# A change to a kernel

A Trainium2 kernel in raw Bass. Each change is traced through the code before it is run; then its result is given, and at the end why.

## The inputs

From the reference program:

~~~python
D_MODEL = 1024
BATCH = 1
SEQ = 256
DEPTH = 2
CTX_LEN = 256
GRID_W = 64
EPS = 1e-6
SSM_WIDTH = 512
SSM_GROUP = 16
SSM_GROUPS = SSM_WIDTH // SSM_GROUP
SSM_STATE = 64
DT_MIN = 0.001
DT_MAX = 0.1
RET_WIDTH = 512
RET_HEADS = 4
RET_HEAD_DIM = RET_WIDTH // RET_HEADS
RET_CHUNK = 128
ROPE_BASE = 10000.0
PEER_HEADS = 8
PEER_NKEYS = 128
PEER_EXPERTS = PEER_NKEYS * PEER_NKEYS
PEER_DKEY = 128
PEER_TOPK = 16
PEER_BLOCK = 128
IN_COLS = SSM_WIDTH + 4 * RET_WIDTH + 2 * D_MODEL
IN_SPLITS = (SSM_WIDTH, SSM_WIDTH + RET_WIDTH, SSM_WIDTH + 2 * RET_WIDTH,
             SSM_WIDTH + 3 * RET_WIDTH, SSM_WIDTH + 4 * RET_WIDTH,
             SSM_WIDTH + 4 * RET_WIDTH + D_MODEL)
kernel_name = "hybrid_s5_retention_peer_diffusion_trunk"
~~~

The reference program's inputs, by name, type and shape:

~~~text
x: float32 [1, 256, 1024]
c: float32 [1, 1024]
ctx: float32 [1, 256, 1024]
c_ctx: float32 [1024]
w_mod: float32 [2, 1024, 6144]
b_mod: float32 [2, 6144]
norm1_g: float32 [2, 1024]
norm2_g: float32 [2, 1024]
w_in: float32 [2, 1024, 4608]
ssm_B_re: float32 [2, 32, 64, 16]
ssm_B_im: float32 [2, 32, 64, 16]
ssm_C_re: float32 [2, 32, 16, 64]
ssm_C_im: float32 [2, 32, 16, 64]
ssm_D: float32 [2, 512]
ssm_lam_re_f: float32 [2, 32, 64]
ssm_lam_im_f: float32 [2, 32, 64]
ssm_log_dt_f: float32 [2, 32]
ssm_lam_re_b: float32 [2, 32, 64]
ssm_lam_im_b: float32 [2, 32, 64]
ssm_log_dt_b: float32 [2, 32]
w_ssm_glu: float32 [2, 512, 2048]
ret_decay_f: float32 [2, 4]
ret_decay_b: float32 [2, 4]
w_ret_up: float32 [2, 512, 1024]
w_out: float32 [2, 1024, 1024]
peer_w_q: float32 [2, 1024, 1024]
peer_sub_keys: float32 [2, 8, 2, 128, 64]
peer_u: float32 [2, 16384, 1024]
peer_v: float32 [2, 16384, 1024]
final_norm_g: float32 [1024]
~~~

## The kernel

This version passes the check below. Parts that the changes do not touch are left out, as marked.

~~~python
import math
from contextlib import ExitStack
import concourse.bass as bass
import numpy as np
from concourse import mybir
P = 128
DM = 1024
KD = DM // P
CTX, SEQ = 256, 256
TL = CTX + SEQ
DEPTH = 2
SSM = 512
NT = 16
CT = SSM // P
RH = 4
GRID_W = 64
EPS = 1e-6
NH, NK, TOPK = 8, 128, 16
# ... lines 19 to 25 stand in the diff
MOD_UNITS = 24
FRONT_UNITS = 6
DIST_UNIT = 1
S5_ITER = 4
MERGE_UNITS, OUT_UNITS, WQ_UNITS = 8, 4, 4
F32 = mybir.dt.float32
F32R = mybir.dt.float32r
BF16 = mybir.dt.bfloat16
# ... lines 34 to 41 left out
C_PAIR = 693
C_N = 757
# ... lines 44 to 81 left out
def dense_tokens(l):
    return DENSE if l < DEPTH - 1 else 192
# ... lines 84 to 126 left out
class Chain:
    def __init__(self, eng, sem):
        self.eng, self.sem, self.n, self.extra = eng, sem, 0, None
# ... lines 130 to 137 left out
    def loop(self, i, per):
        self.start, self.per, self.extra = self.n, per, i * per
# ... lines 140 to 142 left out
def build_program(nc, a, until=None):
    stages = STAGES if until is None else STAGES[:until]
    ctx = ExitStack()
    with ctx:
        def sb(name, shape, dt=F32, on=ctx):
            return on.enter_context(nc.sbuf_tensor(name, shape, dt))
        def sem(name):
            return ctx.enter_context(nc.semaphore(name))
# ... lines 151 to 159 left out
        ehi = sb("ehi", [P, 4, DM], F32R)
        cst = sb("cst", [P, C_N])
# ... lines 162 to 208 left out
        mrow0 = sb("mrow0", [P, 2 * DM], on=sub)
# ... lines 210 to 214 left out
        sb("rows_space", [P, 3 * DM], on=sub)
# ... lines 216 to 235 left out
        mrowL = sb("mrowL", [P, 3 * DM], on=late)
# ... lines 237 to 268 left out
        peer = ExitStack()
        first = ExitStack()
        h2a = sb("h2a", [P, KD, 2, DENSE], F32R, on=first)
        lend = ExitStack()
        idxA = sb("idxA", [P, 3, DENSE], on=lend)
        lend.close()
        yg2 = sb("yg2", [P, DM], on=first)
        ga2 = sb("ga2", [P, NK // SLOTS], on=first)
        first.close()
        first = ExitStack()
        h2b = sb("h2b", [P, KD, 2, 192], F32R, on=first)
        idxB = sb("idxB", [P, 3, 192], on=first)
        actB = sb("actB", [P, 2, 192], on=first)
# ... lines 282 to 288 stand in the diff
        gidx2 = sb("gidx2", [P, NK // SLOTS], U32, on=peer)
        gval2 = sb("gval2", [P, NK // SLOTS], on=peer)
        over = ExitStack()
        spill = sb("spill", [P, 2, NK - NEAR, 8], on=over)
        over.close()
        over = ExitStack()
        h2x = sb("h2x", [P, DM], on=over)
        actA = sb("actA", [P, 2, DENSE], on=over)
        whA = sb("whA", [P, 2, DENSE], F32R, on=over)
        lend = ExitStack()
        zeros = sb("zeros", [P, P], on=lend)
        lend.close()
# ... lines 301 to 312 stand in the diff
        over = ExitStack()
        sq2 = sb("sq2", [P, KD, 256], on=over)
        rs2 = sb("rs2", [P, 256], on=over)
        h2T = sb("h2T", [P, KD, 256], on=over)
        mrow1 = sb("mrow1", [P, 6 * DM], on=over)
        qrT = sb("qrT", [P, NH, 256], on=over)
        keys = sb("keys", [P, NH, 256], on=over)
        sc = sb("sc", [P, 2, NH * 2, NK], on=over)
# ... lines 321 to 338 left out
        over = ExitStack()
        yout = sb("yout", [P, 3, DM], on=over)
        sq3 = sb("sq3", [P, KD, 256], on=over)
        over.close()
        over = ExitStack()
        fout = sb("fout", [P, KD, 256], on=over)
        over.close()
        peer.close()
        ps = ctx.enter_context(nc.psum_tensor("ps", [P, 8, 512], F32))
# ... lines 348 to 385 left out
        hot_eq, hot_times, hot_pool, iota_ready = sem("hot_eq"), sem("hot_times"), sem("hot_pool"), sem("iota_ready")
# ... lines 387 to 390 left out
        gidx_ready, dot_ready, gw_ready, acc_done = sem("gidx_ready"), sem("dot_ready"), sem("gw_ready"), sem("acc_done")
        acc_zero = sem("acc_zero")
        zero_ready = sem("zero_ready")
        lo_ready, fwh_ready, fwl_ready, swh_ready, swl_ready = (
            sem("lo_ready"), sem("fwh_ready"), sem("fwl_ready"), sem("swh_ready"), sem("swl_ready"))
        h_rebuilt, x_again = sem("h_rebuilt"), sem("x_again")
        nat_ready, nat_low = sem("nat_ready"), sem("nat_low")
# ... lines 398 to 405 stand in the diff
        hL = pj[:, 0:KD, 0:CTX]
        iota = cst[:, C_IOTA:C_IOTA + P]
        eps = cst[:, C_EPS:C_EPS + 1]
        def sp_(k):
            return s5p[:, k, :] if k < 6 else s5w[:, k - 6, :]
        def bc_part(l, i, n, s=slice(0, P)):
            if l:
# ... lines 413 to 459 left out
        def _(sp):
            sp.dma_start(cst[:, :], a["consts"]).then_inc(const_in, 16)
# ... lines 462 to 472 left out
            def stream(u, src, count):
# ... lines 474 to 477 left out
                with sp.Fori(0, turns_) as i:
                    for k in range(RING):
                        load(u + head + k, src[bass.ds(i * RING + (head + k), 1)].rearrange("o p n -> (o p) n"), i, RING)
            def load_in(l, k, i=None):
                e, n = BASE[("experts", l, 0)] + k, units_before(("experts", l, 0)) + k - RING
                if i is not None:
                    sp.wait_ge(a_ready, i * RING + (n + 1))
                    src = a["experts"][l, bass.ds(i * RING + k, 1)].rearrange("o p n -> (o p) n")
# ... lines 486 to 491 left out
                sp.dma_start(ring[:, e % RING, 0:DM], src[:, 0:DM]).then_inc(u_in[e % RING], 16)
            def load_out(l, k, i=None):
                e = BASE[("experts", l, 0)] + k
                sp.wait_ge(used[e % RING], e // RING if i is None else i + e // RING)
                src = a["experts"][l, k] if i is None else a["experts"][l, bass.ds(i * RING + k, 1)].rearrange("o p n -> (o p) n")
                sp.dma_start(ring[:, e % RING, DM:2 * DM], src[:, DM:2 * DM]).then_inc(unit_in[e % RING], 16)
# ... lines 498 to 512 left out
            for st in stages:
# ... lines 514 to 580 left out
                elif kind == "gates" and l < DEPTH - 1:
                    gb = groups_before(st)
                    sp.wait_ge(gidx_ready, 1)
                    for s in range(SLOTS):
                        to, of = slice(MORE * s, MORE * (s + 1)), slice(NK // SLOTS * s, NK // SLOTS * (s + 1))
                        sp.dma_start(gidx2[to, :], placei[P - MORE:P, 0, of]).then_inc(more_in, 16)
                        sp.dma_start(gval2[to, :], pick[P - MORE:P, 0, 2, of]).then_inc(more_in, 16)
                    experts_begin(l)
                    with sp.Fori(0, dense_tokens(l) // 16) as i:
                        for b in range(2):
                            count(sp, gate_ready, i * 4 + (gb + 2 * b + 2))
                            sp.dma_start(a["gate_scratch"][bass.ds(i * 2 + b, 1)].rearrange("o p n t -> (o p) n t"),
# ... lines 593 to 615 left out
        def _(pool):
            def gather(l, k):
                at = NK - gathers(l) + k
                pool.indirect_dma_start(gbuf[:, k % 2, :], None, a[f"expert_rows{l}"],
                                        bass.IndirectOffsetOnAxis(gidx[:, at:at + 1], 0)).then_inc(gather_in[k % 2], 16)
            for st in stages:
# ... lines 622 to 633 left out
                elif kind == "gates":
# ... lines 635 to 642 left out
                    for k in range(2):
                        gather(l, k)
                    pool.wait_ge(x_held, 16 * (l + 1))
                    for n in range(dense_tokens(l) // 4):
                        k = 4 * n + 3
                        count(pool, gate_ps, gb + n - 3)
                        pool.tensor_scalar(hot[:, n % 4, 1, 3, :], iota, idxT[:, 1, k:k + 1], idxT[:, 2, k:k + 1],
# ... lines 650 to 667 stand in the diff
                    pool.dma_start(xT[:, lo_, :], a["x_scratch"][:, lo_, :]).then_inc(x_low_back, 16)
                    pool.wait_ge(y_ready, l + 1)
                    pool.dma_start(xT[:, up_, mine], a["x_scratch"][:, up_, mine]).then_inc(x_half_back, 16)
                    pool.dma_start(xT[:, up_, other], a["x_scratch"][:, up_, other]).then_inc(x_back, 16)
                elif kind == "front" and l:
                    pool.wait_ge(nat_low, l + 1)
                    pool.wait_ge(proj_out, 18 * l + 3)
                    pool.tensor_tensor(hL, hHi[:, :, CTX:TL].bitcast(F32), hLo1[:, :, CTX:TL].bitcast(F32),
                                       ALU.add).then_inc(h_rebuilt, 1)
# ... lines 677 to 680 left out
        def _(pe):
            pe.wait_ge(const_in, 48)
            def mm(out, w, x, start, stop, **k):
                return pe.matmul(out, w, x, start=start, stop=stop, **k)
            def norm_mean(st, sqb, w):
                n = norms_before(st)
                for k in range(KD):
                    pe.wait_ge(sq_ready, KD * n + k + 1)
                    last = mm(ps[:, mean_bank(st), 0:w], cst[:, C_ONES_D:C_ONES_D + P], sqb[:, k, :], k == 0, k == KD - 1)
# ... lines 690 to 703 left out
            def mod_columns(l, s0, s1, row, bank, begin=0):
                count(pe, mod_row, l * MOD_UNITS + MOD_UNITS // 6 * s1)
                for c in range(s0 * KD, s1 * KD):
                    at = (c - begin * KD) * P
                    last = mm(ps[:, bank, 2 * c:2 * c + 2], row[:, at:at + P], cst[:, C_SEL:C_SEL + 2], True, True)
                last.then_inc(mod_col, 1)
            for st in stages:
# ... lines 711 to 779 left out
                elif kind == "s5":
# ... lines 781 to 783 left out
                    def chunks(i):
                        n = 4 * l + i
                        pe.wait_ge(ys_ready, max(n - 1, 0))
                        for g in range(8):
                            for h_ in range(2):
                                rows = unat[:, 8 * i + g, :, :].rearrange("p r c -> p (r c)")
                                last = mm(ps[HALF * (1 - h_):HALF * (1 - h_) + HALF, 7, NC * g:NC * g + NC], rows,
# ... lines 791 to 801 left out
                    def taps(i):
# ... lines 803 to 806 left out
                        for g2 in range(2):
                            for pos, at, w, kern in ((0, 16, 112, B_BRE), (7, 128, 16, B_RE), (8, 0, 112, B_FRE)):
                                for c in range(2):
                                    for j in range(4):
# ... lines 811 to 813 left out
                                        last = mm(ps[32 * j:32 * j + 32, 6, o:o + w], b_, kernels[c][:, g, at:at + w],
# ... lines 815 to 876 left out
                    def rotated():
                        pe.wait_ge(s_taken, 4 * (l + 1))
                        pe.wait_ge(proj_out, 18 * l + FRONT_UNITS + 2)
                        for j, src in enumerate((qT, kT)):
                            if j:
                                pe.wait_ge(ys_ready, 4 * (l + 1))
                            for hd in range(RH):
                                last = mm(ps[:, 4 + 2 * j + hd // 2, (hd % 2) * 256:(hd % 2) * 256 + 256],
                                          cst[:, C_PERM:C_PERM + P], src[:, hd, CTX:TL], True, True)
# ... lines 886 to 916 left out
                elif kind == "ret":
# ... lines 918 to 950 left out
                    def means(half):
                        pe.wait_ge(osq_ready, 2 * l + half + 1)
                        for j in range(2 * blocks):
                            hd, t = 2 * half + j // blocks, lo + (j % blocks) * P
                            last = mm(ps[0:8, 3 + 3 * half, 0:P], cst[:, C_STRIP + 7 - j:C_STRIP + 15 - j], osq[:, hd, t:t + P],
# ... lines 956 to 1014 left out
                elif kind == "route":
# ... lines 1016 to 1072 left out
                    if not h or l == DEPTH - 1:
# ... lines 1074 to 1076 left out
                        last.then_inc(rows_ps, 1)
                    if st == ("route", 0, 0):
# ... lines 1079 to 1081 left out
                        last.then_inc(more_ps, 1)
# ... lines 1083 to 1100 left out
                elif kind == "experts":
# ... lines 1102 to 1114 left out
                    def up(k, i):
                        v = u + k
                        pe.wait_ge(ulo_ready, i * RING + (ub + k + 1))
                        hi, lo_ = ehi[:, k % 2, :], elo[:, v % RING, 0:DM]
# ... lines 1119 to 1125 left out
                    def down(k, i, end=False):
# ... lines 1127 to 1129 left out
                        hi, lo_ = ehi[:, 2 + k % 2, :], elo[:, v % RING, DM:2 * DM]
# ... lines 1131 to 1146 left out
                    up(0, 0)
                    with pe.Fori(0, NK // RING - 1) as i:
                        for k in range(RING):
                            up(k + 1, i)
                            down(k, i)
                    for k in range(RING):
                        if k < RING - 1:
# ... lines 1154 to 1163 stand in the diff
                        pair = cst[:, C_PAIR:C_PAIR + 64]
                        for d in range(KD):
                            s_, o = slice(d * P, (d + 1) * P), ps[:, 4 + d // 2, (d % 2) * 256:(d % 2) * 256 + 256]
                            pe.transpose(o[:, 0:P], yout[:, 0, s_], ident)
                            mm(o[:, P:P + 64], yout[:, 1, s_], pair, True, True)
                            last = mm(o[:, P + 64:256], yg[:, s_], pair, True, True)
                            if d % 2:
# ... lines 1171 to 1179 left out
        def _(act):
            own = Chain(act, act_own)
# ... lines 1182 to 1225 left out
            def mod_rows(u, row, first, n, bank):
                with act.Fori(0, n // RING) as i:
                    for k in range(RING):
                        unit_used(act, u + k, i, RING)
                        act.activation(row[:, bass.ds(i * (256 * RING) + 256 * (first + k), 256)],
# ... lines 1231 to 1238 left out
            for st in stages:
                kind, l, h = st
                u = BASE[st]
                if kind == "mod":
                    own.link(act.activation(par[:, N_C:N_C + 16], par[:, N_C:N_C + 16], ACT.Silu))
                    filled(cond0, 1)
                    squares(("norm1", 0, 0), hT, 0, TL)
                    own.link(act.activation(lg[:, :], par[:, N_DEC:N_DEC + 16], ACT.Exp))
                    own.link(act.activation(lg[:, :], lg[:, :], ACT.Copy, scale=-1.0))
# ... lines 1248 to 1251 left out
                    act.activation(sp_(S_COS), sp_(S_T2), ACT.Sin, scale=-1.0,
                                   bias=cst[:, C_HPI:C_HPI + 1]).then_inc(s5_trig, 1)
# ... lines 1254 to 1268 left out
                elif kind == "front":
                    front_high(l, 1)
                    in_order(l)
                    for k in range(FRONT_UNITS):
# ... lines 1273 to 1296 left out
                        if k == 0:
                            act.wait_ge(pow_arg, l + 1)
                            own.link(act.activation(pw[:, 0, :, :], phase[:, :, :], ACT.Abs))
                            act.activation(pw[:, 0, :, :], pw[:, 0, :, :], ACT.Sin, scale=-TWO_PI_IN, bias=cst[:, C_HPI:C_HPI + 1])
# ... lines 1301 to 1306 left out
                elif kind == "s5":
                    lo, hi = layer_width(l)
                    w_ = hi - lo
                    def tables(i):
# ... lines 1311 to 1314 left out
                        own.link(act.activation(cos, phase[:, :, 0:16], ACT.Abs))
                        act.activation(cos, cos, ACT.Sin, scale=-TWO_PI_IN,
                                       bias=cst[:, C_HPI:C_HPI + 1])
# ... lines 1318 to 1457 left out
                elif kind == "route":
# ... lines 1459 to 1464 left out
                    if st == ("route", 0, 0):
                        act.wait_ge(h_ready, KD * (norms_before(("norm2", l, h)) + 1))
                        act.activation(h2d[:, :, :].rearrange("p c (s t) -> p c s t", s=SLOTS),
                                       h2T[:, :, P - MORE:P].unsqueeze(2).to_broadcast([P, KD, SLOTS, MORE]), ACT.Copy
# ... lines 1469 to 1494 left out
                        filled(cond1, 2 + half)
                        if last_mod(st):
                            mod_rows(u + WQ_UNITS, mrow1, EARLY + LATE, LAST, 4)
                        s0, s1 = MOD_PARTS[st]
                        mod_rows(u + WQ_UNITS + last_mod(st), mrow1, MOD_W * s0, MOD_W * (s1 - s0), 4)
                    if not h or l == DEPTH - 1:
                        act.wait_ge(rows_ps, l + 1)
# ... lines 1502 to 1508 stand in the diff
                        shifted(next_route(st), h2T, 256, 0, 3)
                        for k in range(WQ_UNITS):
                            queries_out(k, BASE[("route", 0, 0)], p + 1)
                            scores_out(k, p + 1)
                    act.wait_ge(pick_ps, p + 1)
                    idxT = peer_tiles(l)[1]
                    if l == DEPTH - 1:
# ... lines 1516 to 1522 left out
                    else:
                        act.activation(idxT[:, :, 256:DENSE], ps[:, 0, 0:3 * P].rearrange("p (k t) -> p k t", k=3)[:, :, 0:P - MORE],
                                       ACT.Copy).then_inc(pick_col, 1)
                elif kind == "gates":
# ... lines 1527 to 1544 left out
                    for n in range(ng):
                        if not l and n == 16:
                            act.wait_ge(more_in, 32 * SLOTS)
# ... lines 1548 to 1556 left out
                elif kind == "experts":
                    ub = units_before(st)
                    actT = peer_tiles(l)[3]
                    def u_high(k, i):
                        act.wait_ge(u_in[(u + k) % RING], i * 16 + 16 * ((ub + k) // RING + 1))
                        if k >= 2 or not isinstance(i, int):
                            act.wait_ge(a_ready, i * RING + (ub + k - 1))
                        act.activation(ehi[:, k % 2, :], ring[:, (u + k) % RING, 0:DM], ACT.Copy).then_inc(uhi_ready, 1)
                    act.wait_ge(x_held, 16 * (l + 1))
                    u_high(0, 0)
                    u_high(1, 0)
# ... lines 1568 to 1574 stand in the diff
                    def gathered(n, i):
                        act.wait_ge(dot_ready, i * turn + (gn + n + 1))
# ... lines 1577 to 1585 stand in the diff
                        arrived(act, u + k, i, RING)
                        unit_used(act, u + k - 2, i, RING)
                        act.activation(ehi[:, 2 + k % 2, :], ring[:, (u + k) % RING, DM:2 * DM], ACT.Copy
# ... lines 1589 to 1596 stand in the diff
                        count(act, w_ready, i * RING + (ub + k - 1))
# ... lines 1598 to 1605 stand in the diff
                    for k in range(RING):
                        step(k, NK // RING - 1, k < 2)
                    act.wait_ge(y_ready, l + 1)
                    for tb in (0,) if l else (0, 2):
                        act.activation(yout[:, tb, :], ps[:, 2 * tb:2 * tb + 2, :], ACT.Copy).then_inc(y_copied, 1)
        @block.vector
        def _(dve):
            own = Chain(dve, dve_own)
            link = own.link
# ... lines 1615 to 1632 left out
            def mod_tables(l, s0, s1, src, n_done):
                dve.wait_ge(mod_col, n_done)
                b = par[:, N_BMOD + 48 * l + KD * s0:N_BMOD + 48 * l + KD * s1].unsqueeze(2).to_broadcast([P, KD * (s1 - s0), 2])
                last = v.tensor_tensor(modT[:, l, s0:s1, :, :].rearrange("p s k c -> p (s k) c"),
                                       src.rearrange("p (a c) -> p a c", c=2), b, ALU.add)
                for n in range(2):
                    if s0 <= 3 * n + 1 < s1:
                        link(last)
                        g = par[:, N_G + 16 * l + 8 * n:N_G + 16 * l + 8 * n + 8].unsqueeze(2).to_broadcast([P, 8, 2])
                        link(v.tensor_scalar(gain[:, l, n, :, :], modT[:, l, 3 * n + 1, :, :], 1.0, None, ALU.add))
# ... lines 1643 to 1657 left out
            for st in stages:
                kind, l, h = st
                u = BASE[st]
                if kind == "mod":
# ... lines 1662 to 1668 left out
                    for part in (TP1, TP2, TP3):
                        link(v.scalar_tensor_tensor(sp_(S_TH), sp_(S_K), -part, sp_(S_TH), ALU.mult, ALU.add))
# ... lines 1671 to 1674 left out
                    link(v.scalar_tensor_tensor(sp_(S_RLO), sp_(S_RHI), -TP1, sp_(S_TH), ALU.mult, ALU.add))
                    link(v.scalar_tensor_tensor(sp_(S_RLO), sp_(S_RHI), -TP2, sp_(S_RLO), ALU.mult, ALU.add))
# ... lines 1677 to 1683 left out
                    link(v.tensor_scalar(sp_(S_COS), sp_(S_COS), -1.0, None, ALU.add))
                    link(v.tensor_tensor(sp_(S_T0), lr, lr, ALU.mult))
                    link(v.tensor_tensor(sp_(S_T1), li, li, ALU.mult))
                    link(v.tensor_tensor(sp_(S_T0), sp_(S_T0), sp_(S_T1), ALU.add))
# ... lines 1688 to 1690 left out
                    link(v.tensor_tensor(sp_(S_T0), sp_(S_T0), sp_(S_T1), ALU.add))
# ... lines 1692 to 1698 left out
                elif kind == "norm1":
                    normed(st, rs1, TL, None, 0, lambda k, s: gain[:, l, 0, k, s:s + 1], h_scaled)
                    front_low(l, 0)
                    for k in range(KD):
                        dve.wait_ge(h_ready, KD * norms_before(st) + k + 1)
                        for side in range(2):
                            s_ = slice(256 * side, 256 * side + 256)
                            last = v.scalar_tensor_tensor(by_four(loP[:, k, :], s_), by_four_of(scaled(l, k, s_)),
                                                          modT[:, l, 0, k, side:side + 1], by_four(hiP[:, k, :], s_).bitcast(F32),
                                                          ALU.add, ALU.subtract)
# ... lines 1709 to 1711 left out
                    for k in range(KD):
                        for side in range(2):
                            s_ = slice(256 * side, 256 * side + 256)
                            last = v.scalar_tensor_tensor(low_part(l, k, s_), scaled(l, k, s_), modT[:, l, 0, k, side:side + 1],
                                                          hHi[:, k, s_].bitcast(F32), ALU.add, ALU.subtract)
                    last.then_inc(nat_low, 1)
                elif kind == "norm2":
# ... lines 1719 to 1722 left out
                    t_, w = (slice(0, 192), 192) if l else (slice(0, 256), 256) if h else (slice(256, DENSE), P - MORE)
# ... lines 1724 to 1727 left out
                elif kind == "front":
                    lanes = slice(l * NG, (l + 1) * NG)
                    kk = cst[:, C_POW:C_POW + 17].unsqueeze(1).to_broadcast([P, NG, 17])
# ... lines 1731 to 1738 left out
                    link(v.tensor_tensor(phase[:, :, :], phase[:, :, :], tmp, ALU.add))
# ... lines 1740 to 1752 left out
                    link(v.tensor_tensor(pi, x2, x3, ALU.add))
                    for k in range(3, FRONT_UNITS):
                        front_low(l, k)
                elif kind == "s5":
# ... lines 1757 to 1761 left out
                    def phases(i):
# ... lines 1763 to 1773 left out
                        link(v.tensor_tensor(ph, ph, four(tmp), ALU.add))
                        v.tensor_scalar(ph, ph, 0.5, -0.5, ALU.min, ALU.max).then_inc(phase_ready, 1)
                    def kernel_in(i):
# ... lines 1777 to 1789 left out
                        v.tensor_tensor(q1, q1, x1, ALU.add).then_inc(q_ready, 1)
                        dve.wait_ge(q_ready, n + 1)
                    def kernel_out(i):
# ... lines 1793 to 1798 left out
                        for at, k in ((0, 8), (8, 1)):
                            cr, ci = (bc_part(l, i, m).rearrange("p (g c) -> p g c", c=16).unsqueeze(2).to_broadcast([P, 8, k, 16])
                                      for m in (B_CRE, B_CIM))
                            pr, pi = (pw[:, c, 8 * i:8 * i + 8, 8 + at:8 + at + k].unsqueeze(3).to_broadcast([P, 8, k, 16])
                                      for c in range(2))
                            g0, g1 = (kernels[c][:, :, 16 * at:16 * at + 16 * k].rearrange("p g (k c) -> p g k c", c=16) for c in range(2))
# ... lines 1805 to 1812 left out
                            if at:
# ... lines 1814 to 1817 left out
                    def skips():
                        dve.wait_ge(mod_col, 2)
                        v.tensor_tensor(dsk[:, :, :], cst[:, C_DIAG:C_DIAG + 16].unsqueeze(1).to_broadcast([P, 16, 16]),
                                        par[:, N_D:N_D + 16].unsqueeze(2).to_broadcast([P, 16, 16]), ALU.mult).then_inc(d_ready, 1)
                    def states(i):
# ... lines 1823 to 1838 left out
                        v.tensor_tensor(gr, gr, x[0][:, :, 1:NC], ALU.add)
                        link(v.tensor_tensor(gi, gi, x[1][:, :, 1:NC], ALU.subtract))
                        for c in range(2):
                            flat = gst[:, c, :, :].rearrange("p g c -> p (g c)")
                            last = v.tensor_tensor_scan(flat, scr[:, 2, :], flat, 0.0,
                                                        ALU.mult, ALU.add)
# ... lines 1845 to 1851 left out
                        for c, op in ((0, ALU.subtract), (1, ALU.add)):
# ... lines 1853 to 1879 left out
                elif kind == "ret":
# ... lines 1881 to 1888 left out
                    for hd in range(RH):
                        f = 2 * l * RH + hd
                        last = v.scalar_tensor_tensor(decay[:, hd, 0, :], dist[:, 0, :], lg[:, f:f + 1], dtmp[:, hd, :],
                                                      ALU.mult, ALU.add)
                    last.then_inc(decay_arg, 1)
                    for j, src in enumerate((qT, kT)):
# ... lines 1895 to 1898 left out
                        own.mark(v.tensor_tensor(oT[:, :, 0:256], pp, sin, ALU.mult))
                        link(v.tensor_tensor(src[:, :, CTX:TL], src[:, :, CTX:TL], cos, ALU.mult))
                        v.tensor_tensor(src[:, :, CTX:TL], src[:, :, CTX:TL], oT[:, :, 0:256], ALU.add).then_inc(roped, 1)
                        dve.wait_ge(roped, 2 * l + j + 1)
                    dve.wait_ge(decay_ready, l + 1)
                    v.tensor_tensor(decay[:, :, 1, :], decay[:, :, 1, :], dtmp[:, :, :], ALU.add).then_inc(used[u % RING], 1)
# ... lines 1905 to 1924 left out
                    def gated(half):
# ... lines 1926 to 1928 left out
                        own.mark(v.tensor_tensor(gT[:, s_, lo:hi], oT[:, s_, lo:hi], gT[:, s_, lo:hi], ALU.mult))
# ... lines 1930 to 1932 left out
                    def normal(half):
                        s_ = slice(2 * half, 2 * half + 2)
                        dve.wait_ge(obc_ready, 2 * l + half + 1)
                        dve.wait_ge(dve_own, own.value())
# ... lines 1937 to 1954 left out
                elif kind == "merge":
# ... lines 1956 to 1961 left out
                    for j in range(MERGE_UNITS):
                        dve.wait_ge(sg_ready, KD * l + j + 1)
                        unit_used(dve, u + j)
                        own.mark(v.tensor_tensor(mt1[:, j % 2, 0:w_], ps[:, j % 2, 0:w_], sgb[:, j % 2, 0:w_], ALU.mult))
                        link(v.tensor_tensor(mt2[:, j % 2, 0:w_], ps[:, 4 + j % 2, 0:w_], grT[:, j, lo:hi], ALU.mult))
                        link(v.tensor_tensor(mt1[:, j % 2, 0:w_], mt1[:, j % 2, 0:w_], gsT[:, j, lo:hi], ALU.mult))
                        v.tensor_tensor(mT[:, j, 0:w_], mt1[:, j % 2, 0:w_], mt2[:, j % 2, 0:w_], ALU.add).then_inc(m_ready, 1)
# ... lines 1969 to 1974 left out
                    for j in range(OUT_UNITS):
# ... lines 1976 to 1978 left out
                        for t in range(2):
                            for side in range(lo // CTX, 2):
                                k = 2 * j + t
                                xs = xT[:, k, CTX * side:CTX * side + 256]
                                last = v.scalar_tensor_tensor(
                                    xs, ps[:, out_bank(j) + t, CTX * side - lo:CTX * side - lo + 256],
                                    modT[:, l, 2, k, side:side + 1], xs, ALU.mult, ALU.add)
                        last.then_inc(x_ready, 1)
                elif kind == "route":
# ... lines 1988 to 1991 left out
                    for hd in range(NH + 1):
# ... lines 1993 to 2014 left out
                        if key:
                            one, two = top[:, :, 2 * hd, :], top[:, :, 2 * hd + 1, :]
                            for r0, r1, cols, at in CAND_ROWS:
                                n_, shape = (r1 - r0) * cols, [P, 2, r1 - r0, cols]
                                last = v.tensor_tensor(
                                    cand[:, :, at:at + n_].rearrange("p t (a b) -> p t a b", b=cols),
                                    one[:, :, r0:r1].unsqueeze(3).to_broadcast(shape),
                                    two[:, :, 0:cols].unsqueeze(2).to_broadcast(shape), ALU.add)
# ... lines 2023 to 2033 left out
                    v.tensor_scalar(placei[:, 0, :], place[:, :], -8.0, 0.0, ALU.add, ALU.max)
                    link(v.tensor_scalar(placei[:, 1, :], place[:, :], -24.0, 0.0, ALU.add, ALU.max))
# ... lines 2036 to 2038 left out
                    link(v.scalar_tensor_tensor(ra, place[:, :], -48.0, ra, ALU.add, ALU.max))
                    w0, w1 = sc[:, 0, 0:2, :].rearrange("p a n -> p (a n)"), sc[:, 0, 2:4, :].rearrange("p a n -> p (a n)")
                    v.tensor_scalar(w0, ra, 8.0, 8.0, ALU.mult, ALU.add)
                    link(v.tensor_scalar(w1, ra, 4.0, 24.0, ALU.mult, ALU.add))
                    link(v.scalar_tensor_tensor(w0, ra, 16.0, w0, ALU.mult, ALU.min))
                    link(v.scalar_tensor_tensor(w1, ra, 48.0, w1, ALU.add, ALU.min))
# ... lines 2045 to 2064 left out
                    link(v.tensor_tensor(eq[:, :, 0:8, hw:2 * hw], eq[:, :, 0:8, hw:2 * hw], eq[:, :, 8:16, hw:2 * hw], ALU.add))
                    for n in (4, 2):
                        link(v.tensor_tensor(eq[:, :, 0:n, :], eq[:, :, 0:n, :], eq[:, :, n:2 * n, :], ALU.add))
                    if p:
                        dve.wait_ge(pick_ps, p)
                    for s_ in range(2):
                        last = v.tensor_tensor(pick[:, :, s_, :].rearrange("p t (j h) -> p t j h", h=NH),
                                               eq[:, s_, 0, :].rearrange("p (j t h) -> p t j h", t=2, h=NH),
                                               eq[:, s_, 1, :].rearrange("p (j t h) -> p t j h", t=2, h=NH), ALU.add)
                    dve.wait_ge(exp_out, p + 1)
                    link(v.tensor_reduce(ssum[:, :], b3, AX_X, ALU.add))
# ... lines 2076 to 2081 left out
                    if not h or l == DEPTH - 1:
                        dve.wait_ge(pick_ready, p + 1)
                        v.tensor_copy(gval[:, :], pick[:, 1, 2, :])
                        link(v.scalar_tensor_tensor(place[:, 0:P], pick[:, 1, 0, :], float(NK), pick[:, 1, 1, :],
                                                    ALU.mult, ALU.add))
                        if not h:
                            link(v.scalar_tensor_tensor(place[:, P:2 * P], pick[:, 0, 0, :], float(NK), pick[:, 0, 1, :],
                                                        ALU.mult, ALU.add))
# ... lines 2090 to 2114 left out
                elif kind == "experts":
                    ub = units_before(st)
                    _, _, gate, actT, wh, wl = peer_tiles(l)
                    def u_low(k, i):
                        dve.wait_ge(uhi_ready, i * RING + (ub + k + 1))
                        r = (u + k) % RING
                        v.tensor_tensor(elo[:, r, 0:DM], ring[:, r, 0:DM], ehi[:, k % 2, :].bitcast(F32), ALU.subtract
                                        ).then_inc(ulo_ready, 1)
                    v.memset(yg[:, :], 0.0).then_inc(acc_zero, 1)
                    per, gn = gathers(l) * RING // NK, gathers_before(l)
                    u_low(0, 0)
                    u_low(1, 0)
                    if not l:
# ... lines 2128 to 2145 stand in the diff
                        at = bass.ds(i * per + n, 1)
                        rows = gbuf[:, n % 2, 0:DM]
                        v.scalar_tensor_tensor(rows, rows, 1.0, h2n[:, :], ALU.mult, ALU.mult, accum_out=ga[:, at]
                                               ).then_inc(dot_ready, 1)
                    def add_row(n, i):
                        dve.wait_ge(gw_ready, i * per + (gn + n + 1))
                        dve.wait_ge(acc_zero, 2 * l + 1)
                        dve.wait_ge(acc_done, i * per + (gn + n))
                        at = bass.ds(i * per + n, 1)
                        v.scalar_tensor_tensor(yg[:, :], gbuf[:, n % 2, DM:2 * DM], gw[:, at], yg[:, :], ALU.mult, ALU.add
                                               ).then_inc(acc_done, 1)
                    def step(k, i, ahead, first=0):
                        b, k = k % 2, first + k
                        if not l:
                            dot(k, i)
                        elif k % 2 == 0:
                            dot(k // 2, i)
                        dve.wait_ge(vhi_ready, i * RING + (ub + k + 1))
                        r = (u + k) % RING
                        v.tensor_tensor(elo[:, r, DM:2 * DM], ring[:, r, DM:2 * DM], ehi[:, 2 + b, :].bitcast(F32),
# ... lines 2166 to 2175 stand in the diff
                        unit_used(dve, u + k - 2, i, RING)
                        w_ = actT[:, b, :]
                        if l:
                            g = gate[:, bass.ds(i * RING + k, 1), :].rearrange("p o t -> p (o t)")
                        else:
                            g = gate[:, :, bass.ds(i * RING + k % NEAR, 1), :].rearrange("p m o t -> p m (o t)")
                            w_ = w_.rearrange("p (m t) -> p m t", t=8)
                        link(v.tensor_tensor(w_, w_, g, ALU.mult))
                        link(v.tensor_copy(wh[:, b, :], actT[:, b, :]))
                        parts = ((slice(128, 192), slice(0, 64)), (slice(0, 128), slice(64, 192))) if l else (
                            (slice(0, DENSE), slice(0, DENSE)),)
# ... lines 2187 to 2191 left out
                    def turns(first, n):
                        with dve.Fori(0, n) as i:
                            own.loop(i, 2 * RING)
                            for k in range(RING):
                                step(k, i, True, first)
                            own.end(n)
# ... lines 2198 to 2210 left out
                    for k in range(KD):
# ... lines 2212 to 2216 left out
                        for side in range(l, 2):
                            xs = xT[:, k, CTX * side:CTX * side + 256]
                            y_ = ps[:, 4 + k // 2, (k % 2) * 256:(k % 2) * 256 + 256] if l else ps[:, k, CTX * side:CTX * side + 256]
                            last = v.scalar_tensor_tensor(xs, y_, modT[:, l, 5, k, side:side + 1], xs, ALU.mult, ALU.add)
                        last.then_inc(x_ready, 1)
def constants():
    c = np.zeros((P, C_N), np.float32)
    c[:, C_ID:C_ID + P] = np.eye(P)
    c[:, C_ONES_D:C_ONES_D + P] = 1.0 / DM
# ... lines 2226 to 2240 left out
    c[np.arange(P), C_PAIR + np.arange(P) % 64] = 1.0
# ... lines 2242 to 2248 left out
    for d in range(P):
        at = (t // GRID_W if d < 64 else t % GRID_W).astype(np.float32) * freqs[d % 32]
        m[d, M_COS:M_COS + SEQ] = np.cos(at)
        m[d, M_SIN:M_SIN + SEQ] = np.sin(at)
# ... lines 2253 to 2256 left out
def layouts(i):
# ... lines 2258 to 2271 left out
    parts = [tiles(w, 1).reshape(L, 8, P, 512) for w in (glu[:, :, :DM], glu[:, :, DM:], up)]
# ... lines 2273 to 2289 left out
    ut = f("peer_u").reshape(L, NK, NK, KD, P).transpose(0, 2, 4, 3, 1).reshape(L, NK, P, DM)
    vt = f("peer_v").reshape(L, NK, NK, DM).transpose(0, 2, 1, 3)
# ... lines 2292 to 2312 left out
def kernel(**inputs):
# ... lines 2314 to 2320 left out
    aps["gate_scratch"] = nc.dram_tensor("gate_scratch", (DENSE // 8, P, NK - NEAR, 8), F32, kind="Internal").ap()
# ... lines 2322 to 2325 left out
    return np.ascontiguousarray(got.transpose(1, 0, 2).reshape(DM, SEQ).T)[None]
~~~

## The check

Each version is built for the chip and then run in the instruction-level simulator with its race detector on. The run must end, and the outputs must be finite and agree with the reference within bounds. A version can fail by a data race, a semaphore race, a deadlock, NaN or inf, wrong values, a read of memory that it has not written, or a refusal by the build. The simulator fills memory that was never written with NaN and refuses most reads of bytes that still belong to an earlier tile.

## Change 1, to the kernel above

~~~diff
--- before.py
+++ after.py
@@ -19,7 +19,7 @@
 CAND_ROWS = ((0, 1, 16, 0), (1, 4, 8, 16), (4, 8, 4, 40), (8, 16, 1, 56))
 CANDS = 64
 HALF = 64
-DENSE, SLOTS = 352, 4
+DENSE, SLOTS = 320, 2
 MORE = 384 - DENSE
 RING = 4
 SLOT = 2048
@@ -282,7 +282,7 @@
         wB = sb("wB", [P, 2, 384], F32R, on=first)
         whB, wlB = wB[:, :, 0:192], wB[:, :, 192:384]
         first.close()
-        sb("first_space", [P, KD * 2 * DENSE + 3 * DENSE], on=peer)
+        sb("first_space", [P, KD * 2 * DENSE + DM + NK // SLOTS], on=peer)
         h2n = sb("h2n", [P, DM], on=peer)
         gidx = sb("gidx", [P, NK], U32, on=peer)
         gval = sb("gval", [P, NK], on=peer)
@@ -301,12 +301,11 @@
         wlA = sb("wlA", [P, 2, DENSE], F32R, on=over)
         ga = sb("ga", [P, NK], on=over)
         gw = sb("gw", [P, NK], on=over)
-        quad = sb("quad", [P, MORE], on=over)
         gbuf = sb("gbuf", [P, 2, 2 * DM], on=over)
         yg = sb("yg", [P, DM], on=over)
         last_ = ExitStack()
         gateA = sb("gateA", [P, DENSE // 8, NEAR, 8], on=last_)
-        gbufX = sb("gbufX", [P, 2 * DM], on=last_)
+        gbufX = sb("gbufX", [P, 2, 2 * DM], on=last_)
         last_.close()
         gateB = sb("gateB", [P, NK, 192], on=over)
         over.close()
@@ -398,8 +397,9 @@
         gate_back = sem("gate_back")
         spill_out = [sem(f"spill_out{b}") for b in range(2)]
         gather_in = [sem(f"gather_in{b}") for b in range(2)]
-        rows_ps, more_ps, more_in, more_moved, quad_ready = sem("rows_ps"), sem("more_ps"), sem("more_in"), sem("more_moved"), sem("quad_ready")
-        more_rows, more_dot, more_gw, more_acc = sem("more_rows"), sem("more_dot"), sem("more_gw"), sem("more_acc")
+        rows_ps, more_ps, more_in, more_moved = sem("rows_ps"), sem("more_ps"), sem("more_in"), sem("more_moved")
+        more_rows = [sem(f"more_rows{k}") for k in range(2)]
+        more_dot, more_gw, more_acc = sem("more_dot"), sem("more_gw"), sem("more_acc")
         y_copied, h2d_ready, shift_in = sem("y_copied"), sem("h2d_ready"), sem("shift_in")
         fin_ready = sem("fin_ready")
         ident = cst[:, C_ID:C_ID + P]
@@ -650,18 +650,19 @@
                                            ALU.is_equal, ALU.mult).then_inc(hot_pool, 1)
                 elif kind == "experts":
                     def gather_more(j):
-                        pool.indirect_dma_start(gbufX[:, :], None, a["expert_rows0"],
-                                                bass.IndirectOffsetOnAxis(gidx2[:, j:j + 1], 0)).then_inc(more_rows, 16)
+                        pool.indirect_dma_start(gbufX[:, j % 2, :], None, a["expert_rows0"],
+                                                bass.IndirectOffsetOnAxis(gidx2[:, j:j + 1], 0)).then_inc(more_rows[j % 2], 16)
                     if not l:
                         pool.wait_ge(more_in, 32 * SLOTS)
+                        gather_more(0)
                         pool.wait_ge(more_moved, 1)
-                        gather_more(0)
+                        gather_more(1)
                     for k in range(2, gathers(l)):
                         pool.wait_ge(acc_done, gathers_before(l) + k - 1)
                         gather(l, k)
-                        if not l and k % RING == 0 and k >= RING:
-                            pool.wait_ge(more_acc, k // RING)
-                            gather_more(k // RING)
+                        if not l and k % 2 and 3 <= k < NK - 1:
+                            pool.wait_ge(more_acc, (k - 1) // 2)
+                            gather_more((k + 1) // 2)
                     lo_, up_ = slice(0, KD // 2), slice(KD // 2, KD)
                     mine, other = slice(CTX, TL), slice(0, CTX)
                     pool.wait_ge(a_ready, units_before(st) + NK)
@@ -1154,10 +1155,10 @@
                             up(k + 1, NK // RING - 1)
                         down(k, NK // RING - 1, k == RING - 1)
                         if not l and k == RING - 2:
-                            pe.wait_ge(quad_ready, 1)
                             pe.wait_ge(more_acc, NK // SLOTS)
+                            pair = cst[:, C_PAIR:C_PAIR + MORE]
                             for n in range(2):
-                                mm(ps[P - MORE:P, 4 + n, :], quad[:, :], yg2[:, n * 512:(n + 1) * 512], False, True)
+                                mm(ps[P - MORE:P, 4 + n, :], pair, yg2[:, n * 512:(n + 1) * 512], False, True)
                     pe.wait_ge(acc_done, gathers_before(l) + gathers(l))
                     if l:
                         pe.wait_ge(y_copied, 5)
@@ -1502,7 +1503,7 @@
                         act.activation(h2n[:, :], ps[:, 4:6, :].rearrange("p b d -> p (b d)"), ACT.Copy)
                     if st == ("route", 0, 0):
                         act.wait_ge(more_ps, 1)
-                        act.activation(gbufX[:, 0:DM], ps[:, 6:8, :].rearrange("p b d -> p (b d)"), ACT.Copy)
+                        act.activation(gbufX[:, 1, 0:DM], ps[:, 6:8, :].rearrange("p b d -> p (b d)"), ACT.Copy)
                     act.wait_ge(exp_in, p + 1)
                     act.activation(best[:, :, :, :], best[:, :, :, :], ACT.Exp).then_inc(exp_out, 1)
                     if next_route(st):
@@ -1568,7 +1569,7 @@
                     if not l:
                         for parity in range(2):
                             act.wait_ge(spill_out[parity], 8 * spills_before(st))
-                        act.activation(h2x[:, :], gbufX[:, 0:DM], ACT.Copy).then_inc(more_moved, 1)
+                        act.activation(h2x[:, :], gbufX[:, 1, 0:DM], ACT.Copy).then_inc(more_moved, 1)
                     else:
                         act.wait_ge(shift_in, 32)
                     turn, gn = gathers(l) * RING // NK, gathers_before(l)
@@ -1577,9 +1578,9 @@
                         at, from_ = bass.ds(i * turn + n, 1), bass.ds(i * turn + (n + NK - gathers(l)), 1)
                         own.link(act.activation(ga[:, at], ga[:, at], ACT.Gelu))
                         act.activation(gw[:, at], ga[:, at], ACT.Copy, scale=gval[:, from_]).then_inc(gw_ready, 1)
-                    def gathered_more(i):
-                        act.wait_ge(more_dot, i + 1)
-                        at = bass.ds(i, 1)
+                    def gathered_more(j, i):
+                        act.wait_ge(more_dot, i * 2 + (j + 1))
+                        at = bass.ds(i * 2 + j, 1)
                         own.link(act.activation(ga2[:, at], ga2[:, at], ACT.Gelu))
                         act.activation(ga2[:, at], ga2[:, at], ACT.Copy, scale=gval2[:, at]).then_inc(more_gw, 1)
                     def step(k, i, ahead):
@@ -1589,8 +1590,6 @@
                                        ).then_inc(vhi_ready, 1)
                         if not l:
                             gathered(k, i)
-                            if k == 1:
-                                gathered_more(i)
                         elif k % 2 == 0:
                             gathered(k // 2, i)
                         act.wait_ge(a_ready, i * RING + (ub + k + 1))
@@ -1598,8 +1597,10 @@
                         act.activation(actT[:, k % 2, :], ps[:, 6 + k % 2, 0:dense_tokens(l)], ACT.Gelu).then_inc(act_ready, 1)
                         if ahead:
                             u_high(k + 2, i)
+                        if not l and k % 2 == 0:
+                            gathered_more(k // 2, i)
                     with act.Fori(0, NK // RING - 1) as i:
-                        own.loop(i, turn + (l == 0))
+                        own.loop(i, turn + 2 * (l == 0))
                         for k in range(RING):
                             step(k, i, True)
                         own.end(NK // RING - 1)
@@ -2128,18 +2129,16 @@
                         dve.wait_ge(hot_times, groups_before(st))
                         dve.wait_ge(hot_pool, groups_before(st))
                         v.memset(yg2[:, :], 0.0).then_inc(acc_zero, 1)
-                        v.tensor_tensor(quad[:, :], cst[:, C_PAIR:C_PAIR + MORE], cst[:, C_PAIR + MORE:C_PAIR + 2 * MORE], ALU.add
-                                        ).then_inc(quad_ready, 1)
                     def dot_more(j, i):
-                        dve.wait_ge(more_rows, i * 16 + 16 * (j + 1))
-                        rows = gbufX[:, 0:DM]
-                        v.scalar_tensor_tensor(rows, rows, 1.0, h2x[:, :], ALU.mult, ALU.mult, accum_out=ga2[:, bass.ds(i + j, 1)]
+                        dve.wait_ge(more_rows[j % 2], i * 16 + 16 * (j // 2 + 1))
+                        rows = gbufX[:, j % 2, 0:DM]
+                        v.scalar_tensor_tensor(rows, rows, 1.0, h2x[:, :], ALU.mult, ALU.mult, accum_out=ga2[:, bass.ds(i * 2 + j, 1)]
                                                ).then_inc(more_dot, 1)
                     def add_more(j, i):
-                        dve.wait_ge(more_gw, i + (j + 1))
+                        dve.wait_ge(more_gw, i * 2 + (j + 1))
                         dve.wait_ge(acc_zero, 2)
-                        dve.wait_ge(more_acc, i + j)
-                        v.scalar_tensor_tensor(yg2[:, :], gbufX[:, DM:2 * DM], ga2[:, bass.ds(i + j, 1)], yg2[:, :], ALU.mult, ALU.add
+                        dve.wait_ge(more_acc, i * 2 + j)
+                        v.scalar_tensor_tensor(yg2[:, :], gbufX[:, j % 2, DM:2 * DM], ga2[:, bass.ds(i * 2 + j, 1)], yg2[:, :], ALU.mult, ALU.add
                                                ).then_inc(more_acc, 1)
                     def dot(n, i):
                         gather_arrived(dve, l, n, i)
@@ -2166,10 +2165,10 @@
                                         ALU.subtract).then_inc(vlo_ready, 1)
                         if not l:
                             add_row(k, i)
-                            if k % RING == 1:
-                                dot_more(k // RING, i)
-                            elif k % RING == 2:
-                                add_more(k // RING, i)
+                            if k % 2:
+                                add_more(k // 2, i)
+                            else:
+                                dot_more(k // 2, i)
                         elif k % 2:
                             add_row(k // 2, i)
                         dve.wait_ge(act_ready, i * RING + (ub + k + 1))
~~~

### Trace

**Step 1, the diff in order.**
- Constants: DENSE 352→320, SLOTS 4→2, so MORE 32→64. Touches every shape built from them.
- `first_space`: tail 3*DENSE → DM + NK//SLOTS.
- `quad` dropped; `gbufX` gets two slots.
- Semaphores: `quad_ready` dropped, `more_rows` becomes two.
- Pool: `gather_more(0)` moves before the `more_moved` wait; new cadence on odd k.
- PE: `pair` replaces `quad` into `ps[64:128, 4+n]`.
- ACT route: h2 rows go to `gbufX[:,1,0:DM]`; experts: copied to `h2x` from there.
- ACT: `gathered_more(j, i)`, moved to the end of even steps; `own.loop` count changed.
- DVE: `quad` add dropped; `dot_more` on even steps, `add_more` on odd ones.

**Step 2, token split.** 320 + 64 + 128 = 512. Route (0,0) supplies P-MORE = 64 dense tokens, 256..319. ACT fills `idxT[:, :, 256:DENSE]`, 64 columns, from `[:, :, 0:P - MORE]`, also 64. `h2d` is viewed as s=2, t=64, and its source `h2T[:, :, P - MORE:P].unsqueeze(2)` matches. Gates: 320//4 = 80 groups; SP runs 20 turns of two blocks = 40 = DENSE//8 scratch rows. The shapes agree.

**Step 3, gidx2 and gval2.** s=0 takes partitions 0:64 and columns 0:64; s=1 takes partitions 64:128 and columns 64:128. Sources are partitions 64:128. Four DMAs of 16 give `more_in` 64 = 32*SLOTS. Both tensors are fully written, and both waits ask for the full value.

**Step 4, space in words.** `h2a` 5120, `idxA` 960, `yg2` 1024, `ga2` 64: `first_space` = 5120+1088 = 6208 covers either use. The h2b group is 3072+576+384+768 = 4800. Both fit. From the base B after `gval2`: h2x 1024, actA/whA/wlA 640 each, ga and gw 256, gbuf 4096, yg 1024: 8320. gateA is 320*NEAR. NEAR's value is not printed. With NEAR = 64, old 22528+2048 and new 20480+4096 both equal gateB's 24576, so the peak does not grow; B itself falls by 480-64 = 416. With a smaller NEAR, gateB would dominate by more.

**Step 5, is gbufX alive under another tile?** Taking NEAR = 64, slot 1 begins at B+30848; the old buffer began at B+31072. Printed route tiles through `sc` end at B+18688. The tiles of lines 321 to 338 are left out, so whether they end below 30848 cannot be totalled; no printed line shows a collision. Slot 0 spans B+28800..30848, previously the tail of gateA, which ACT filled late in gates. `gather_more(0)` comes after Pool's gates loop (which counts `gate_ps` to gb+76) and after `more_in`, so the index and score reads by SP are over. In the printed lines the route use of that area is past.

**Step 6, yout.** `yout` spans B..B+3072; wlA now ends at 2944, so `yout` newly covers `ga` (2944..3071). Could a late read of `ga` be hit? ACT's Copy of `ga` raises `gw_ready`, DVE `add_row` waits on it before producing the last w tile, PE consumes that, and ACT writes `yout` after `act.wait_ge(y_ready, l + 1)`. Ordered. `gw` starts exactly at 3072.

**Step 7, Pool cadence.** Initial J=0 and J=1. k=3: `more_acc` ≥ 1, J=2 into slot 0, whose J=0 was added. k=5: ≥ 2, J=3 into slot 1. Middle k=63: ≥ 31, J=32 after J=30. Last k=125: ≥ 62, J=63 after J=61. k=127 issues none. That is 64 gathers, 32 per slot. Only one gather is in flight per semaphore, so partial increments cannot mix.

**Step 8, DVE values.** i=0: step 0 dots J=0, waiting `more_rows[0]` ≥ 16; step 1 adds it; step 2 dots J=1 with `more_rows[1]` ≥ 16; step 3 adds it. i=31: J=62 and 63 wait 512. When `turns` uses first=64, j=32 and 33 both give j//2=16, hence i*16+272, right for each slot. `add_more` waits `more_acc` ≥ J, which orders the `yg2` updates, and `more_gw` ≥ J+1. `ga2` indices reach 63.

**Step 9, lost transitive wait.** Formerly `more_rows` implied `more_moved`, hence `h2x` written. Now J=0 does not. Does `dot_more(0)` read `h2x` early? DVE step 0 first does `dve.wait_ge(vhi_ready, ...)`. ACT raises that from its step 0, issued after the `h2x` copy; the Trainium skill's TensorE page calls ACT strict FIFO, and the increment fires on completion of the later activation. That wait covers `h2x`. Slot 1 is overwritten only after `more_moved`.

**Step 10, ACT.** `gathered_more` runs at k=0 and 2, two own links per turn; loop count 4+2 = 6 matches. i=31 waits `more_dot` 63 and 64. DVE raises them in steps 0 and 2 before its own `act_ready` wait, so neither queue blocks the other. `u_high(k+2)` precedes the wait as well.

**Step 11, possible cycle at the end.** PE, after down(126), waits `more_acc` 64, now raised in DVE step 127 rather than 126. Before `add_more` that step needs gather 127 (`acc_done` 126), `vhi_ready` for 127 (ACT needs unit 125 used, already done) and `gw_ready`. up(127) was issued before down(126). Nothing there needs down(127), so no cycle. DVE step 2m needs J=m; Pool's matching `more_acc` m-1 comes at step 2m-3. It advances.

**Step 12, PE merge.** `C_PAIR` has 64 columns, one where p%64 = column, matching slot layout 64s+t. Output starts at partition 64 with M=64, a legal column position; fp32 on both operands. It accumulates with start False in quadrants 2 and 3, while the dense part of that bank holds 64 tokens, quadrants 0 and 1. The Trainium skill's PSUM page has the bits cleared per bank × quadrant. The clearing matmul is left out; `zeros` is a [P, P] tile, consistent with all quadrants, but its width is unseen.

**Step 13, weighing.** No printed line yields a fault. The riskiest new access is DVE's first read of `h2x`, closed by the `vhi_ready` wait. Residual doubt lies in hidden overlays and the unseen clearing of quadrant 2. The forecast is that the version will pass.

Verdict before the run: it passes the check (chance of passing: 77 in 100).

### Result

The version passed the check. It also gave the right result on a Trainium2 chip.

## Why change 1 passed

A near version failed with a data race:

~~~text
RaceCondition: Single-core race (core 0)
READ(h2n) without proper synchronization with prior op WRITE(yg2) which is DVE instruction #1283, but this READ is only synchronized with DVE instructions through #1279.
Prior Instruction I-12635 : DVE Memset wait:S[hot_pool]>=80 out=[dt.float32@yg2_set:[[1024, 128], [1, 1024]]] mode=Const constant=0  update:S[acc_zero]++1
[cut]
~~~

From that version to this one:

~~~diff
--- before.py
+++ after.py
@@ -283,5 +283,5 @@
         whB, wlB = wB[:, :, 0:192], wB[:, :, 192:384]
         first.close()
-        sb("first_space", [P, KD * 2 * DENSE + 3 * DENSE], on=peer)
+        sb("first_space", [P, KD * 2 * DENSE + DM + NK // SLOTS], on=peer)
         h2n = sb("h2n", [P, DM], on=peer)
         gidx = sb("gidx", [P, NK], U32, on=peer)
~~~

The riskiest place is the space reserved under `h2n`. `h2a` takes 8\*2\*320 = 5120 words, and after it either `idxA` (3\*320 = 960) or `yg2` plus `ga2` (1024 + 64 = 1088) is laid. With the old sizes both tails were 1056 words (3\*352 and 1024 + 32), so `3 * DENSE` happened to cover both. Now the second is larger, and `KD * 2 * DENSE + DM + NK // SLOTS` = 6208 reserves it exactly.

The near version kept `3 * DENSE`: `first_space` was 6080, so `h2n` began 128 words too early. `h2n[0:64]` lay on the last 64 words of `yg2`, and `h2n[64:128]` on all of `ga2`. The message shows this: the DVE Memset of `yg2` (I-12635, #1283) is the prior write, and the read of `h2n` is ordered only through #1279. The reader is likely the first `dot`, whose operand is `h2n[:, :]`.

The rule comes from the code: the reservation must cover the longest tile set laid in it. Ordering alone would not have saved the near version, since the memset zeroes live `h2n` values and the `ga2` writes follow. Its values on a chip were not run.

The trace in hindsight. Step 4 decided it: it summed 5120 + 1088 = 6208 and compared both users of `first_space`, which is exactly what the near version broke. It did not add that `3 * DENSE` would fall 128 words short. The recount agrees on the fall of B by 416, the base sum 8320, the last gather at k=125 waiting for 62, and the ACT count of 6. Steps 4 and 5 assumed NEAR = 64 and step 8 assumed first=64 for `turns`; those lines are left out. Step 12 leaned on the size of `zeros`, since the clearing matmul is left out. The pass, in the simulator and on the chip, settles the open doubts over hidden overlays and over clearing the quadrants at partitions 64 to 127.

To carry over. When a size constant changes, recompute every hand-written reservation against each set of tiles laid in it. An expression naming one set may have covered the other only because the two were equal at the old sizes.
